# A change to a kernel

A Trainium2 kernel in raw Bass. Each change is traced through the code before it is run; then its result is given, and at the end why.

## The inputs

From the reference program:

~~~python
D_MODEL = 1024
BATCH = 1
SEQ = 512
DEPTH = 2
DEC_BATCH = 8
DEC_SEQ = 1
PAST_LEN = 2048
PAGE_SIZE = 128
PLE_DIM = 256
N_MIXERS = 2
N_A = (DEPTH + 1) // 2
N_B = DEPTH // 2
EPS = 1e-6
ML_HEADS = 4
ML_DV = D_MODEL // ML_HEADS
ML_DK = ML_DV // 2
ML_CHUNK = 64
ML_HK = ML_HEADS * ML_DK
ML_IN = 2 * ML_HK + 2 * D_MODEL + 2 * ML_HEADS
FORGET_BIAS = 3.0
SW_HEADS = 16
SW_KV_HEADS = 4
SW_HD = D_MODEL // SW_HEADS
SW_GROUP = SW_HEADS // SW_KV_HEADS
WINDOW = 128
SW_BLOCK = WINDOW
SW_IN = (SW_HEADS + 2 * SW_KV_HEADS) * SW_HD
ROPE_THETA = 10000.0
D_FF = 2816
CONV_W = 3
kernel_name = "hybrid_mlstm_swa_convffn_decode_step"
_drawn_inputs = setup_inputs
def setup_inputs(seed: int = 0) -> dict:
    key = jax.random.key(seed)
    ks = iter(jax.random.split(key, 32))
    def nrm(shape, scale=1.0):
        return jax.random.normal(next(ks), shape, jnp.float32) * scale
    nbuf = min(WINDOW, PAST_LEN)
    D = D_MODEL
    return {
        "x_prompt": nrm((BATCH, SEQ, D)),
        "x_sample": nrm((DEC_BATCH, DEC_SEQ, D)),
        "p_prompt": nrm((DEPTH, BATCH, SEQ, PLE_DIM)),
        "p_sample": nrm((DEPTH, DEC_BATCH, DEC_SEQ, PLE_DIM)),
        "state_mlstm_C": nrm((N_A, DEC_BATCH, ML_HEADS, ML_DK, ML_DV)),
        "state_mlstm_n": nrm((N_A, DEC_BATCH, ML_HEADS, ML_DK)),
        "state_mlstm_m": nrm((N_A, DEC_BATCH, ML_HEADS)),
        "cache_swa_k": nrm((N_B, DEC_BATCH, nbuf, SW_KV_HEADS, SW_HD)),
        "cache_swa_v": nrm((N_B, DEC_BATCH, nbuf, SW_KV_HEADS, SW_HD)),
        "state_conv": nrm((DEPTH, DEC_BATCH, CONV_W - 1, 2 * D_FF)),
        "g_pre_mix": 1.0 + nrm((DEPTH, D), 0.02),
        "g_post_mix": 1.0 + nrm((DEPTH, D), 0.02),
        "g_pre_ffn": 1.0 + nrm((DEPTH, D), 0.02),
        "g_post_ffn": 1.0 + nrm((DEPTH, D), 0.02),
        "g_ple": 1.0 + nrm((DEPTH, D), 0.02),
        "ml_w_in": nrm((N_A, D, ML_IN), D ** -0.5),
        "ml_b_gate": nrm((N_A, 2 * ML_HEADS), 0.1) + jnp.repeat(jnp.array([0.0, FORGET_BIAS], jnp.float32), ML_HEADS),
        "ml_w_out": nrm((N_A, D, D), D ** -0.5),
        "sw_w_in": nrm((N_B, D, SW_IN), D ** -0.5),
        "sw_sinks": nrm((N_B, SW_HEADS), 0.5),
        "sw_w_out": nrm((N_B, SW_HEADS * SW_HD, D), (SW_HEADS * SW_HD) ** -0.5),
        "ffn_w_up": nrm((DEPTH, D, 2 * D_FF), D ** -0.5),
        "ffn_conv_w": nrm((DEPTH, CONV_W, 2 * D_FF), CONV_W ** -0.5),
        "ffn_conv_b": nrm((DEPTH, 2 * D_FF), 0.02),
        "ffn_w_down": nrm((DEPTH, D_FF, D), D_FF ** -0.5),
        "ple_w_proj": nrm((DEPTH, PLE_DIM, D), PLE_DIM ** -0.5),
        "ple_w_gate": nrm((DEPTH, D, D), D ** -0.5),
    }
def setup_inputs(seed=0):
    import zlib
    import numpy as np
    out = dict(_drawn_inputs(seed))
    spreads = {}
    factors = {'g_post_ffn': 3.377, 'g_ple': 200.0, 'sw_sinks': 8.0}
    for name, (base, spread) in spreads.items():
        noise = np.random.default_rng([zlib.crc32(name.encode()), seed]).standard_normal(out[name].shape)
        drawn = base * np.exp(spread * noise) if base else spread * noise
        out[name] = __import__('jax').numpy.asarray(drawn.astype(out[name].dtype))
    for name, factor in factors.items():
        out[name] = (out[name] * factor).astype(out[name].dtype)
    return out
~~~

## The kernel

This version passes the check below. Parts that the changes do not touch are left out, as marked.

~~~python
from contextlib import ExitStack
import concourse.bass as bass
from concourse import mybir
F32 = mybir.dt.float32
F32R = mybir.dt.float32r
BF16 = mybir.dt.bfloat16
ALU = mybir.AluOpType
ACT = mybir.ActivationFunctionType
AXX = mybir.AxisListType.X
P = 128
D = 1024
KT = D // P
SEQ, DEC = 512, 8
T = SEQ + DEC
HT = T // 2
NL = 2
EPS = 1e-6
NH, DV = 4, 256
DK_SCALE = float(P) ** -0.5
NB = SEQ // P
HD = 64
NKV, NG = 4, 4
NQ = NKV * NG
QK_SCALE = float(HD) ** -0.5
PAST, WINDOW, THETA = 2048, 128, 10000.0
# ... lines 26 to 90 left out
G_PRE_MIX, G_POST_MIX, G_PRE_FFN, G_POST_FFN, G_PLE = range(5)
C_IDENT, C_ONES, C_CAUSAL, C_BAND = 0, P, 2 * P, 3 * P
C_SEL = 5 * P
# ... lines 94 to 99 stand in the diff
    def __init__(self, eng, sem):
        self.eng, self.sem, self.n = eng, sem, 0
    def did(self, ins):
        ins.then_inc(self.sem, 1)
        self.n += 1
    def link(self, ins):
        self.did(ins)
        self.eng.wait_ge(self.sem, self.n)
def build(nc, g):
    with ExitStack() as ctx:
# ... lines 110 to 124 left out
        def sem(name):
            return ctx.enter_context(nc.semaphore(name))
# ... lines 127 to 145 left out
        cv = sb("cv", [P, T])
# ... lines 147 to 159 left out
        ident = const[:, C_IDENT:C_IDENT + P]
# ... lines 161 to 163 left out
        sel = const[0:NH, C_SEL:C_SEL + NH * P].rearrange("k (h m) -> k h m", h=NH)
# ... lines 165 to 210 left out
        state = [cv[:, 0:DV + 1], cv[:, DV + 1:2 * (DV + 1)], state2[:]]
# ... lines 212 to 215 left out
        erow = u[0:NH, 1, 0:SEQ]
# ... lines 217 to 219 left out
        srow = ml("srow", [NH, 3, DEC])
# ... lines 221 to 230 left out
        sw = Region(low_at)
        vs = sw("vs", [P, 2, T])
        vst = sw("vst", [P, NB, NKV * HD])
        assert sw.top <= arena
        att = at("att", [P, KT, T], xL_at)
        sw = Region(xH_at)
        soft_early = sw("soft_early", [P, 2, 4, 2 * P + 1])
        softT_early = sw("softT_early", [P, 2, 2, 3 * P])
        assert sw.top <= xL_at
        sw = Region(arena + size([P, KT, T]))
        soft_late = sw("soft_late", [P, 2, 4, 2 * P + 1])
        softT_late = sw("softT_late", [P, 2, 2, 3 * P])
        assert sw.top <= after_px
        sw = Region(after_px)
        y_sw = at("y_sw", [P, KT, T], arena)
        qk = sw("qk", [P, 2 + KT, T])
# ... lines 247 to 249 left out
        assert sw.top >= em.top
        vc_at = extra_at + (NEXTRA - 1) * 2 * KT * P * 4
        kc = sw("kc", [P, DEC, 2, WINDOW + 1])
# ... lines 253 to 259 stand in the diff
        spreadB = sw("spreadB", [P, P], BF16)
        bandB = sw("bandB", [P, NQ // 2, 2, 2, HD + 1], BF16)
        maskedB = sw("maskedB", [P, HD], BF16)
        partsB = sw("partsB", [P, 3, NQ // 2], BF16)
        sm = sw("sm", [P, 2, 2, 4])
# ... lines 265 to 271 stand in the diff
        s_const, s_x, s_gain, s_gb = sem("const_in"), sem("x_in"), sem("gain_in"), sem("gate_bias_in")
        s_raw = [sem(f"weights_in{k}") for k in range(NRING + NEXTRA)]
        s_high, s_low = sem("weights_high"), sem("weights_low")
        s_x_mid, s_const_rest = sem("x_middle_in"), sem("const_rest_in")
# ... lines 276 to 294 left out
        s_st, s_nabs, s_ln, s_rows, s_rexp = (sem("state_in"), sem("gate_abs"), sem("gate_ln"),
                                              sem("rows_ready"), sem("rows_exp"))
        s_cols, s_dml, s_wcol, s_bcr = sem("cols_ready"), sem("col_shift"), sem("wcol_ready"), sem("cols_read")
# ... lines 298 to 310 left out
        s_swc, s_qz, s_rot, s_rotr, s_swk, s_rope = (sem("window_in"), sem("qpad_zero"), sem("rotated"),
                                                    sem("rot_read"), sem("consts_rounded"), sem("rope_done"))
        s_vt, s_vtr, s_qp, s_sps, s_sz, s_se = (sem("v_turned"), sem("v_turn_read"), sem("qpad_ready"),
# ... lines 314 to 319 stand in the diff
        STORED_L0 = 9
        block = ctx.enter_context(nc.Block())
        def tokens(q):
# ... lines 323 to 331 left out
        def bank(stage, c):
            if stage[:2] == "up":
                return side if c == 2 else tile[c % 2 if c < SPLIT else (c + 1) % 2]
            if stage[:4] == "down":
                return tile[(c + 1) % 2]
            if stage[:3] == "ple":
                return side if c == 2 else tile[(c + 1) % 2 if c < SPLIT else c % 2]
            if stage == "kv":
                return side if c == 2 else tile[c % 2 if c < SPLIT else (c + 1) % 2]
            if stage == "qkv" and c == 0:
                return side
# ... lines 343 to 349 left out
        def p_bank(j):
            return (side, tile[0])[j % 2]
        def first_key(gi):
            return HD if gi % 4 == 0 else 0
        def soft_of(gi):
# ... lines 355 to 360 stand in the diff
            n = (KT * q + c) % 4
            return tile[n // 2][:, n % 2, 0:HT]
        @block.sync
        def _(sp):
# ... lines 365 to 372 left out
            def load(stage, k):
# ... lines 374 to 393 left out
                if stage == "sout" and k == KT - 1:
                    sp.wait_ge(s_spv, 1)
                sp.dma_start(raw[SLOT[c]][:, 0:DEPTHK[stage] * P], g.weights[stage][k]).then_inc(s_raw[SLOT[c]], 16)
            for stage in ORDER:
                for k in range(2 if stage == "kv" else 0, COUNT[stage]):
                    load(stage, k)
                    if stage == "kv" and k == 2:
                        sp.dma_start(const[:, C_CAUSAL:], g.const[:, C_CAUSAL:]).then_inc(s_const_rest, 16)
# ... lines 402 to 408 left out
        def update(k):
            return cv[:, k % 2 * HT:(k % 2 + 1) * HT]
        def band_and_sinks(pool):
            made = Chain(pool, s_made)
            pool.wait_ge(s_const_rest, 16)
            made.did(nc.gpsimd.memset(bandB[:], 0.0))
            made.did(nc.gpsimd.memset(maskedB[:], 0.0))
            made.link(nc.gpsimd.tensor_copy(spreadB[:], band[:, 0:P]))
            made.did(nc.gpsimd.memset(maskedB[0:HD, :], NEG))
            pool.wait_ge(s_swc, 16 * 3)
            value = sinks[:, 0:NQ // 2]
# ... lines 420 to 469 left out
        def _(pool):
# ... lines 471 to 484 left out
            pool.dma_start(g.v_s[0:WINDOW - 1], g.vc_in[1:WINDOW]).then_inc(s_out, 16)
# ... lines 486 to 529 left out
            for layer in range(NL):
# ... lines 531 to 542 left out
                if layer == 0:
                    pool.wait_ge(s_mm, CHUNK0["ple0"] + 1 + NEXTRA)
                    nc.gpsimd.memset(qpad[:], 0.0).then_inc(s_qz, 1)
                    for dst, src in ((sinks[:], g.sinks), (cos_t[:], g.cos_t), (sin_t[:], g.sin_t)):
                        pool.dma_start(dst, src).then_inc(s_swc, 16)
                    band_and_sinks(pool)
                    pool.wait_ge(s_rope, 2 + KT)
                    pool.dma_start(g.k_p, qk[:, 0:2, SEQ - WINDOW:SEQ]).then_inc(s_out, 16)
                    pool.dma_start(g.v_p, vs[:, :, SEQ - WINDOW:SEQ]).then_inc(s_out, 16)
                    pool.wait_ge(s_qp, 1)
                    pool.dma_start(g.k_s, kc[:, :, :, 1:WINDOW + 1]).then_inc(s_out, 16)
                    pool.wait_ge(s_vtr, 3)
                    pool.dma_start(g.v_s[WINDOW - 1], vnew[:]).then_inc(s_out, 16)
# ... lines 556 to 559 left out
        def _(act):
# ... lines 561 to 569 left out
            def root(stage, q, dst):
                act.wait_ge(s_ss, SUM[stage, q])
                nc.scalar.activation(dst[:, tokens(q)], sums[:, q, 0:HT], ACT.Sqrt, bias=eps[:, 0:1],
                                     scale=1.0 / D).then_inc(s_root, 1)
            def pre_root(stage, q):
                act.wait_ge(s_squ, KT + PREROOT[stage, q])
                nc.scalar.activation(rstd[:, tokens(q)], sums[:, q, 0:HT], ACT.Sqrt, bias=eps[:, 0:1],
                                     scale=1.0 / (32 * D)).then_inc(s_rootp, 1)
            def group_sums(stage, q):
                act.wait_ge(s_psum, PREROOT[stage, q])
                nc.scalar.activation(square(stage, q, 0), sums[:, q, 0:HT], ACT.Copy).then_inc(s_psumr, 1)
# ... lines 581 to 602 left out
            def first_high(half):
                act.wait_ge(s_raw[0] if half else s_raw0, 16)
                part = slice(half * KT // 2 * P, (half + 1) * KT // 2 * P)
                nc.scalar.activation(wH[0][:, part], raw[0][:, part], ACT.Copy).then_inc(s_high if half else s_high0, 1)
# ... lines 607 to 636 left out
            nc.scalar.activation(erow, brow[:], ACT.Exp, scale=-1.0).then_inc(s_rexp, 1)
            nc.scalar.activation(srow[:], srow[:], ACT.Exp).then_inc(s_rexp, 1)
            def decays(n):
# ... lines 640 to 646 left out
                for j in range(NB):
                    block = slice(j * P, j * P + P)
                    last = nc.scalar.activation(prob[:, n % 2, block], cg[:, block], ACT.Exp, bias=acol[:, j, n:n + 1])
                last.then_inc(s_expd, 1)
# ... lines 651 to 692 left out
            def feed_forward(layer, mixer, y, beside):
# ... lines 694 to 734 left out
                def hid_high(p):
                    act.wait_ge(s_gated, FT * layer + p + 1)
                    nc.scalar.activation(touch[:], eps[:], ACT.Copy)
                    nc.scalar.activation(hidH[:, p, :], cv[:], ACT.Copy).then_inc(s_hh, 1)
# ... lines 739 to 858 left out
            def exps(gi):
# ... lines 860 to 864 left out
                for c in range(4):
                    last = nc.scalar.activation(
                        soft_of(gi)[:, c, w.start + HD * (c % 2):w.stop + HD * (c % 2)], tile[k][:, c // 2, :].rearrange("p (c s) -> p c s", c=2)[:, c % 2, w],
                        ACT.Exp, bias=sm[:, k, 0, c:c + 1], accum_out=sm[:, k, 1, c:c + 1])
                last.then_inc(s_soft, 1)
            def turn_read(gi):
# ... lines 871 to 874 left out
                nc.scalar.activation(softT_of(gi)[:, 0, n], side[:, 0, n], ACT.Copy).then_inc(s_tua, 1)
# ... lines 876 to 940 left out
        def _(pe):
# ... lines 942 to 974 left out
            def square_group(stage, q, part):
                pe.wait_ge(s_sq, SQ0[stage] + KT * q + 4 * part + 4)
                if part == 0:
                    pe.wait_ge(s_root, ROOT[POST[stage], q])
                for j in range(4):
                    mm = nc.tensor.matmul(sums[32 * j:32 * j + 32, q, 0:HT], ones[:, 0:32], square(stage, q, 4 * part + j),
                                          start=(part == 0), stop=(part == 1), skip_group_check=True)
                if part:
                    mm.then_inc(s_psum, 1)
            def square_sum(stage, q):
                pe.wait_ge(s_psumr, PREROOT[stage, q])
                nc.tensor.matmul(sums[:, q, 0:HT], ones, square(stage, q, 0), start=True, stop=True).then_inc(s_squ, 1)
            def y_sum(stage, q):
# ... lines 988 to 993 left out
                nc.tensor.matmul(sums[:, q, 0:HT], ones, acc[:, tokens(q)], start=True, stop=False)
                pe.wait_ge(s_yr, YREAD0[stage] + (KT * (q + 1) if stage[:4] != "down" else KT + q))
                nc.tensor.matmul(sums[:, q, 0:HT], ones, sq[:, (KT - 1) % 2, tokens(q)], start=False, stop=True
# ... lines 997 to 1012 left out
            for q in range(2):
                for k in range(KT):
                    j = k % 4
                    mm = nc.tensor.matmul(sums[32 * j:32 * j + 32, q, 0:HT], ones[:, 0:32], squares[:, k, tokens(q)],
                                          start=(k < 4), stop=(k >= 4), skip_group_check=True)
# ... lines 1018 to 1020 left out
            for q in range(2):
                mm = nc.tensor.matmul(sums[:, q, 0:HT], ones, acc[:, tokens(q)], start=True, stop=True)
# ... lines 1023 to 1029 left out
            def turn_tile(i):
                if i >= 2:
                    pe.wait_ge(s_trd if i % 2 == 0 else s_tra, i // 2)
                if i >= 4 and i % 4 == 0:
                    pe.wait_ge(s_tsr, i // 4)
                nc.tensor.transpose(sums[0:DEC, 0, (i % 4) * P:(i % 4 + 1) * P], kvq[:, i, SEQ:T], ident)
# ... lines 1036 to 1054 stand in the diff
                    mm = nc.tensor.matmul(sums[32 * n:32 * n + DEC, 1, 0:DV], qmask[:, b % 2, n, :],
                                          cring[:, b % 2, n, :], start=b == 0, stop=b == DEC - 1,
                                          skip_group_check=True)
                mm.then_inc(s_snum, 1)
            def sample_products(b):
# ... lines 1060 to 1064 left out
                for n in range(NH):
                    mm = nc.tensor.matmul(side[:, n // 2, (n % 2) * DV:(n % 2 + 1) * DV], kst[:, n, :],
# ... lines 1067 to 1070 left out
            for c in range(COUNT["qo"]):
# ... lines 1072 to 1074 left out
                if c < NH:
                    def turning(k):
                        if c == 0 and k == 1:
# ... lines 1078 to 1089 stand in the diff
                if n >= 2:
                    pe.wait_ge(s_prob, n - 1)
                for j in range(NB):
# ... lines 1093 to 1117 left out
            def turn_numerators(n):
                pe.wait_ge(s_nr, NB * (n + 1))
                pe.wait_ge(s_afin, n + 1)
                for half in range(2):
                    for b in range(NB):
                        mm = nc.tensor.transpose(side[:, half, b * P:b * P + P],
                                                 ytok[n % 2][:, b, half * P:half * P + P], ident)
# ... lines 1125 to 1132 left out
            for half in range(2):
                mm = nc.tensor.transpose(side[:, 1, half * P:half * P + STOK], stok[:, half * P:half * P + P],
                                         ident[0:STOK, 0:STOK])
# ... lines 1136 to 1138 left out
            nc.tensor.matmul(side[:, 0, 0:NH * DEC], ones, ntmp[:, 0].rearrange("p n b -> p (n b)"),
# ... lines 1140 to 1211 left out
            def feed_forward(layer, mixer, beside):
# ... lines 1213 to 1244 left out
                for k0 in range(KT - 1):
                    for part in range(2):
                        c = d0 + 2 * k0 + part
                        if k0 == 0:
                            pe.wait_ge(s_hid, FT * layer + (part + 1) * DKH)
# ... lines 1250 to 1325 left out
            def window_scores(gi):
# ... lines 1327 to 1335 left out
                for e in range(2):
                    for half in range(2):
# ... lines 1338 to 1340 left out
                        at0 = 1 if e == 0 and n > 0 else 0
                        nc.tensor.matmul(banks[half][:, e, at0 + 2 * HD - HD * m + k0:at0 + 3 * HD], queries[r, gp, m * P:m * P + P],
                                         qk[r, gp // 2, k0:HD * m + HD], start=e == 0, stop=False,
                                         skip_group_check=True)
                for half in range(2):
                    added = bandB[:, 2 * gp + half, :, :, :]
                    if n == 0:
                        nc.tensor.matmul(banks[half][:, 0, HD:2 * HD], spreadB[:], maskedB[:],
                                         start=False, stop=False, skip_group_check=True)
                        mm = nc.tensor.matmul(banks[half][:, :, 2 * HD:3 * HD + 1], spreadB[:],
                                              added[:, 1, 1, :].unsqueeze(1).to_broadcast([P, 2, HD + 1]),
                                              start=False, stop=True, skip_group_check=True)
                    else:
                        mm = nc.tensor.matmul(banks[half].rearrange("p c (b s) -> p c b s", b=2)[:, :, :, 0:HD + 1],
                                              spreadB[:], added, start=False, stop=True, skip_group_check=True)
                mm.then_inc(s_score, 1)
            def turn(gi):
# ... lines 1358 to 1366 left out
                for half in range(2):
                    earlier, later = soft[:, 2 * half, :], soft[:, 2 * half + 1, :]
                    nc.tensor.transpose(side[:, half, 2 * P:3 * P], later[:, P:2 * P], ident)
                    if gi % 4 == 0:
                        mm = nc.tensor.transpose(side[:, half, P:2 * P], earlier[:, P:2 * P], ident)
                    else:
                        nc.tensor.transpose(side[:, half, 0:P], earlier[:, 1:1 + P], ident)
                        nc.tensor.matmul(side[:, half, P:2 * P], later[:, 0:P], ident, is_transpose=True,
                                         start=True, stop=False, skip_group_check=True)
                        mm = nc.tensor.matmul(side[:, half, P:2 * P], earlier[:, 1 + P:1 + 2 * P], ident, is_transpose=True,
                                              start=False, stop=True, skip_group_check=True)
                mm.then_inc(s_tu, 1)
            def weigh(gi):
                gp, n = divmod(gi, 4)
# ... lines 1381 to 1387 left out
                outs = [[sums[HD * half:HD * half + HD, e, 0:P] for e in range(2)] for half in range(2)]
                lower, upper = slice(0, HD), slice(HD, P)
                for half in range(2):
                    nc.tensor.matmul(outs[half][1], vst[:, n, heads[half]], softT_of(gi)[:, half, 2 * P:3 * P],
                                     start=True, stop=n == 0, skip_group_check=True)
                if n > 0:
                    for half in range(2):
                        nc.tensor.matmul(outs[half][0], vst[:, n - 1, heads[half]], softT_of(gi)[:, half, 0:P],
                                         start=True, stop=False, skip_group_check=True)
                for half in range(2):
                    mm = nc.tensor.matmul(outs[half][0], vst[lower, n, heads[half]], softT_of(gi)[lower, half, P:2 * P],
                                          start=n == 0, stop=True, skip_group_check=True)
                if n > 0:
                    for half in range(2):
                        mm = nc.tensor.matmul(outs[half][1], vst[upper, n - 1, heads[half]],
                                              softT_of(gi)[upper, half, P:2 * P],
                                              start=False, stop=True, skip_group_check=True)
                mm.then_inc(s_pv, 1)
            def sample_scores(c0, c1):
# ... lines 1407 to 1414 stand in the diff
                pe.wait_ge(s_spn, 2)
                nc.tensor.transpose(side[:, 0, 0:P], sp[:, 0:P], ident)
                nc.tensor.matmul(side[:, 0, P:2 * P], ones, spd, start=True, stop=True).then_inc(s_spt, 1)
# ... lines 1418 to 1427 stand in the diff
                        pe.wait_ge(s_xr, XSET["qkv"] + k + 1)
                        mm = product(CHUNK0["qkv"] + c, k, (pxH, pxL), k, bank("qkv", c), k == 0, k == KT - 1)
                    if k1 == KT:
# ... lines 1431 to 1439 left out
                for q in range(2):
                    mm = nc.tensor.matmul(sums[:, q, 0:HT], ones, acc[:, tokens(q)], start=True, stop=True)
# ... lines 1442 to 1475 left out
            weigh(groups - 1)
            def samples_beside(c):
                if c == 1:
# ... lines 1479 to 1484 stand in the diff
            chain = Chain(dve, s_dve)
            def low(stage, k):
                c = CHUNK0[stage] + k
# ... lines 1488 to 1491 left out
            def one_over(stage, q, dst):
                dve.wait_ge(s_root, ROOT[stage, q])
                chain.link(nc.vector.reciprocal(dst, dst))
            def pre_one_over(stage, q):
                dve.wait_ge(s_rootp, PREROOT[stage, q])
                chain.link(nc.vector.reciprocal(rstd[:, tokens(q)], rstd[:, tokens(q)]))
# ... lines 1498 to 1503 left out
            def residual(post, pre, y, layer, g_post, g_pre):
                def step(k, q):
# ... lines 1506 to 1512 left out
                    if 1 <= k <= KT:
                        dve.wait_ge(s_update, n + k)
                        nc.vector.tensor_tensor(h[:, k - 1, tokens(q)], h[:, k - 1, tokens(q)], update(k - 1), ALU.add
# ... lines 1516 to 1533 left out
            def add_unit(stage, c, q):
                dve.wait_ge(s_yr, YREAD0[stage] + KT * q + c + 1)
                dve.wait_ge(s_acc, ACC0[stage] + 1 + (KT - 1) * q + c)
                nc.vector.tensor_tensor(acc[:, tokens(q)], acc[:, tokens(q)], sq[:, c % 2, tokens(q)], ALU.add
# ... lines 1538 to 1540 left out
            def first_low(half):
                dve.wait_ge(s_high if half else s_high0, 1)
                part = slice(half * KT // 2 * P, (half + 1) * KT // 2 * P)
                nc.vector.tensor_tensor(wL[0][:, part], raw[0][:, part], wH[0][:, part].bitcast(F32), ALU.subtract
# ... lines 1545 to 1562 left out
            nc.vector.tensor_copy(halves(acc[:]), sums[:, :, 0:HT]).then_inc(s_partr, 1)
# ... lines 1564 to 1585 left out
            def shift_rows():
# ... lines 1587 to 1593 left out
                nc.vector.tensor_scalar(srow[:, 2, :], mout[:, 1:], -1.0, None, ALU.mult).then_inc(s_rows, 1)
# ... lines 1595 to 1607 left out
            def gate_columns():
                dve.wait_ge(s_cols, 1)
                chain.did(nc.vector.tensor_copy(acol[:].rearrange("p b n -> p (b n)"), sums[:, 1, 0:16]))
                chain.did(nc.vector.tensor_copy(wscol[:], sums[0:DEC, 1, 16:16 + NH]))
                chain.did(nc.vector.tensor_copy(ecol[:].rearrange("p b n -> p (b n)"), sums[:, 1, 160:160 + NB * NH]))
                chain.link(nc.vector.tensor_copy(sbc[:].rearrange("p n a b -> p (n a b)"), sums[:, 1, 32:128]))
            def column_shifts():
                dve.wait_ge(s_mspread, 16 * NH)
                for n in range(NH):
                    nc.vector.tensor_tensor(wcol[:, 0:NB, n], acol[:, :, n], ends(n), ALU.subtract)
                    last = nc.vector.tensor_tensor(wcol[:, NB:, n], ends(n)[:, 0:NB - 1], ends(n)[:, 1:NB], ALU.subtract)
                last.then_inc(s_dml, 1)
            def turn_read(i):
# ... lines 1621 to 1624 left out
                if i % 4 == 3:
                    dst = (ktoks, vtoks, vtoks)[i // 4][:].rearrange("b n d -> b (n d)")
                    c = (i // 8) * 512
                    nc.vector.tensor_copy(dst[:, c:c + 512], sums[0:DEC, 0, :]).then_inc(s_tsr, 1)
# ... lines 1629 to 1650 left out
            def new_memory(b):
# ... lines 1652 to 1660 left out
                for n in range(NH):
                    last = nc.vector.scalar_tensor_tensor(
                        out=cring[:, b % 2, n, :], in0=cring[:, b % 2, n, :], scalar=sbc[:, n, 0, b:b + 1],
                        in1=side[:, n // 2, (n % 2) * DV:(n % 2 + 1) * DV], op0=ALU.mult, op1=ALU.add)
                last.then_inc(s_cnew, 1)
# ... lines 1666 to 1674 left out
            def states(n, j0=0, j1=NB):
                for j in range(j0, j1):
# ... lines 1677 to 1680 left out
                    else:
                        dve.wait_ge(s_state, NB * n + j)
                        step = nc.vector.scalar_tensor_tensor(out=after, in0=state[j - 1], scalar=wcol[:, NB + j - 1, n:n + 1],
                                                              in1=num_bank(j), op0=ALU.mult, op1=ALU.add)
                    step.then_inc(s_state, 1)
            def denominators(n, pairs=(0, 1)):
                for i in pairs:
                    dve.wait_ge(s_num, NB * n + 2 * i + 2)
                    at0 = NB * (n % 2) + 2 * i
                    r = rden[:, at0:at0 + 2]
                    total = pair(i)[:, :, DV]
                    chain.link(nc.vector.scalar_tensor_tensor(out=r, in0=total, scalar=-1.0, in1=ecol[:, 2 * i:2 * i + 2, n],
                                                              op0=ALU.mult, op1=ALU.max))
                    chain.link(nc.vector.tensor_tensor(r, total, r, ALU.max))
                    nc.vector.reciprocal(r, r).then_inc(s_den, 1)
            def gated(n):
                dve.wait_ge(s_numt, n + 1)
                for half in range(2):
                    o = kvq[:, NH + 2 * n + half, 0:SEQ]
                    last = nc.vector.tensor_tensor(o, side[:, half, :], o, ALU.mult)
                last.then_inc(s_afin, 1)
# ... lines 1702 to 1705 left out
            dve.wait_ge(s_const_rest, 16)
            for c in range(COUNT["qo"]):
                if c < NH:
                    for i in range(3 * c, 3 * c + 3):
                        turn_read(i)
# ... lines 1711 to 1719 stand in the diff
                if c == 3:
                    mask(0)
                if c == 4:
# ... lines 1723 to 1730 left out
            nc.vector.tensor_copy(stok[:], sums[0:STOK, 1, 0:DV]).then_inc(s_stok, 1)
# ... lines 1732 to 1734 left out
            chain.link(nc.vector.tensor_tensor(ntmp[:, 0], kvq[:, 0:NH, SEQ:T], wnew, ALU.mult))
            chain.link(nc.vector.tensor_tensor(nst[:], nst[:], ntmp[:, 0], ALU.add))
            nc.vector.tensor_tensor(ntmp[:, 0], nst[:], kvq[:, 3 * NH:4 * NH, SEQ:T], ALU.mult).then_inc(s_prod, 1)
            def sample_outputs():
                dve.wait_ge(s_qns, 1)
                flat_rs = rs[:].rearrange("p n b -> p (n b)")
                nc.vector.tensor_scalar(flat_rs, side[:, 0, 0:NH * DEC], 1.0, None, ALU.mult).then_inc(s_qnr, 1)
                dve.wait_ge(s_qnr, 1)
                chain.link(nc.vector.scalar_tensor_tensor(out=flat_rs, in0=flat_rs, scalar=-1.0, in1=flat_rs,
                                                          op0=ALU.mult, op1=ALU.max))
                chain.link(nc.vector.tensor_tensor(rs[:], rs[:], sbc[:, :, 2, :], ALU.max))
                chain.link(nc.vector.reciprocal(rs[:], rs[:]))
                dve.wait_ge(s_st_t, 1)
                for half in range(2):
                    chain.did(nc.vector.tensor_tensor(
                        stmp[:, :, half, :],
                        side[:, 1, half * P:half * P + P].rearrange("p (n x) -> p n x", n=NH)[:, :, 0:DEC],
# ... lines 1752 to 1778 left out
            def feed_forward(layer, mixer, y, beside):
# ... lines 1780 to 1829 left out
                def conv(c):
# ... lines 1831 to 1835 left out
                    nc.vector.scalar_tensor_tensor(out=dst[:, 0:SEQ], in0=ur[:, 1:SEQ + 1], scalar=taps[:, r, 1:2],
                                                   in1=dst[:, 0:SEQ], op0=ALU.mult, op1=ALU.add).then_inc(s_c1, 1)
# ... lines 1838 to 1840 left out
                    nc.vector.scalar_tensor_tensor(out=dst[:, 0:SEQ], in0=ur[:, 0:SEQ], scalar=taps[:, r, 0:1],
                                                   in1=dst[:, 0:SEQ], op0=ALU.mult, op1=ALU.add).then_inc(s_cc, 1)
                    if r:
                        dve.wait_ge(s_silu, FT * layer + c // 2 + 1)
                        dve.wait_ge(s_cc, UP * layer + c + 1)
                        nc.vector.tensor_tensor(cv[:], cg[:], cv[:], ALU.mult).then_inc(s_gated, 1)
# ... lines 1847 to 1859 left out
                for c in range(COUNT[down] - 2):
# ... lines 1861 to 1864 left out
                    if c % 2:
# ... lines 1866 to 1868 left out
                        nc.vector.tensor_tensor(acc[:], acc[:], sq[:, k % 2, :], ALU.add).then_inc(s_acc, 1)
# ... lines 1870 to 1893 left out
                last = layer + 1 == NL
                if not last:
                    clear_acc()
                def embed_square(c):
                    dve.wait_ge(s_psq, c + 1)
                    dve.wait_ge(s_acc, ACC0["qkv"] + c + 1)
                    nc.vector.tensor_tensor(acc[:], acc[:], sq[:, c % 2, :], ALU.add).then_inc(s_acc, 1)
                def gated_sum(c):
# ... lines 1902 to 1905 left out
                    nc.vector.tensor_tensor(cv[:], sg[c % 4], pwo[:, c, :], ALU.mult).then_inc(s_side, 1)
                    dve.wait_ge(s_side, KT * layer + c + 1)
                    nc.vector.tensor_tensor(h[:, c, :], h[:, c, :], cv[:], ALU.add).then_inc(s_h, 1)
# ... lines 1909 to 1916 left out
                def last_chunk():
                    n, c = KT * (layer + 1), KT - 1
                    dve.wait_ge(s_h, n - 1)
                    for q in range(2):
# ... lines 1921 to 1927 left out
                        nc.vector.tensor_tensor(cv[:, tokens(q)], sg[3][:, tokens(q)], pwo[:, c, tokens(q)], ALU.mult
                                                ).then_inc(s_side, 1)
                        dve.wait_ge(s_side, n + q)
                        nc.vector.tensor_tensor(h[:, c, tokens(q)], h[:, c, tokens(q)], cv[:, tokens(q)], ALU.add
# ... lines 1932 to 1942 left out
                if not last:
# ... lines 1944 to 1947 left out
                if last:
# ... lines 1949 to 1956 left out
            chain.link(nc.vector.tensor_scalar(sst[:, 7:8], sinks[:, NQ // 2:NQ // 2 + 1], -1.0, None, ALU.mult))
            def rope_products(t):
# ... lines 1959 to 1962 left out
                nc.vector.tensor_tensor(cv[:], rotated[:, t % 2, :], sin_t[:], ALU.mult).then_inc(s_rotr, 1)
            def rope_sum(t):
                dve.wait_ge(s_rotr, t - 1)
                if t < 4:
                    last = nc.vector.tensor_tensor(qk[:, t - 2, :], cg[:], cv[:], ALU.add)
                else:
                    gp, i = divmod(t - 4, 2)
                    nc.vector.tensor_tensor(sample_pairs[:, gp, DEC * i:DEC * i + DEC], cg[:, SEQ:T], cv[:, SEQ:T], ALU.add)
                    last = nc.vector.tensor_tensor(
                        queries[:, gp, :].rearrange("p (m i q) -> p m i q", i=2, q=HD)[:, :, i, :],
                        cg[:, 0:SEQ].rearrange("p (m q) -> p m q", q=HD), cv[:, 0:SEQ].rearrange("p (m q) -> p m q", q=HD),
                        ALU.add)
                last.then_inc(s_rope, 1)
# ... lines 1976 to 1978 left out
            def turned_values():
                for i in range(2):
                    dve.wait_ge(s_vt, i + 1)
                    nc.vector.tensor_copy(vst[:, :, i * P:i * P + P], side[:, i, :].rearrange("p (b c) -> p b c", b=NB)
                                          ).then_inc(s_vtr, 1)
                dve.wait_ge(s_vt, 3)
                nc.vector.tensor_copy(vnew[:], sums[0:DEC, 0, 0:2 * P]).then_inc(s_vtr, 1)
            def sample_queries():
                dve.wait_ge(s_rope, 2 + KT)
# ... lines 1988 to 2000 stand in the diff
            c4 = cv[:, 0:P].rearrange("p (b g e) -> p b g e", b=DEC, g=2)
            def sample_shift():
                dve.wait_ge(s_sps, 1)
                chain.link(nc.vector.tensor_reduce(sst[:, 0:1], tile[0][:, 1, 0:WINDOW + 1], AXX, ALU.max, negate=True))
                chain.link(nc.vector.tensor_tensor(sst[:, 1:2], sst[:, 0:1], nsink, ALU.min))
                nc.vector.tensor_tensor(sst[:, 2:3], sst[:, 1:2], nsink, ALU.subtract).then_inc(s_sz, 1)
            def sample_normalise():
                dve.wait_ge(s_se, 2)
                chain.link(nc.vector.tensor_tensor(sst[:, 5:6], sst[:, 3:4], sst[:, 4:5], ALU.add))
                chain.link(nc.vector.reciprocal(sst[:, 6:7], sst[:, 5:6]))
                nc.vector.tensor_scalar(sp, sp, sst[:, 6:7], None, ALU.mult).then_inc(s_spn, 1)
                dve.wait_ge(s_spn, 1)
# ... lines 2013 to 2028 stand in the diff
                        last = nc.vector.tensor_copy(att[r, 4 * G:4 * G + 4, SEQ:T],
                                                     c4[r, :, G, 4 * half:4 * half + 4].rearrange("p b j -> p j b"))
                last.then_inc(s_satt, 1)
# ... lines 2032 to 2040 left out
            def normalise(gi):
# ... lines 2042 to 2044 left out
                chain.link(nc.vector.reciprocal(sm[:, k, 1, :], sm[:, k, 1, :]))
                for c in range(4):
                    at0 = HD if c % 2 else 1 if gi % 4 else 0
                    keys = soft_of(gi)[:, c, at0 + lo:at0 + 3 * HD]
                    last = nc.vector.tensor_scalar(keys, keys, sm[:, k, 1, c:c + 1], None, ALU.mult)
                last.then_inc(s_norm, 1)
            def turn_read(gi):
# ... lines 2052 to 2055 left out
                nc.vector.tensor_copy(softT_of(gi)[:, 1, n], side[:, 1, n]).then_inc(s_tud, 1)
# ... lines 2057 to 2061 left out
            def sample_steps(c):
                if c == 0:
                    sample_normalise()
# ... lines 2065 to 2070 stand in the diff
                    nc.vector.tensor_tensor(xL[:, :, SEQ:T], att[:, :, SEQ:T], xH[:, :, SEQ:T].bitcast(F32), ALU.subtract
                                            ).then_inc(s_xr, 1)
            for c in range(COUNT["qkv"]):
# ... lines 2074 to 2135 left out
    half = HD // 2
# ... lines 2137 to 2230 left out
~~~

## The check

Each version is built for the chip and then run in the instruction-level simulator with its race detector on. The run must end, and the outputs must be finite and agree with the reference within bounds. A version can fail by a data race, a semaphore race, a deadlock, NaN or inf, wrong values, a read of memory that it has not written, or a refusal by the build. The simulator fills memory that was never written with NaN and refuses most reads of bytes that still belong to an earlier tile. The race detector takes semaphore waits and drains, with what follows from them, as order. Queue order serves between TensorE's matmuls and transposes, except in the row-tile case below; on another engine it does not order a compute instruction's write after an earlier compute instruction's read, whatever the distance. It also counts as data races, when nothing orders them, two engines on one PSUM bank and 32-partition quadrant, reads included; two matmuls from different row tiles of one tiling mode into one bank and quadrant; and two Pool instructions in which different Q7 cores both read or both write the same 16 partitions, the cores being counted from each operand's start partition. A wait on an engine's compute instruction covers its earlier compute instructions. Most reads of SBUF or PSUM bytes last written under another tensor's name are refused, padding included.

## Change 1, to the kernel above

~~~diff
--- before.py
+++ after.py
@@ -94,6 +94,7 @@
 C_THREE = C_SEL + NH * P
 C_EYE = C_THREE + DEC
 C_ALL = C_EYE + DEC * DEC
+SSTEP = 40
 STACK = 64 + DEC
 STOK = 32 * (NH - 1) + DEC
 class Chain:
@@ -253,7 +254,7 @@
         vc = at("vc", [P, DEC, NKV * HD], vc_at)
         cos_t = sw("cos_t", [P, T])
         sin_t = sw("sin_t", [P, T])
-        qpad = sw("qpad", [P, DEC * (2 * P + NQ)])
+        qpad = sw("qpad", [P, NQ + DEC * 2 * SSTEP])
         vnew = sw("vnew", [DEC, NKV * HD])
         sinks = sw("sinks", [P, NQ // 2 + 4])
         rest = sw("rest", [P, NQ // 2])
@@ -265,7 +266,7 @@
         assert sw.top <= vc_at
         sp = u[:, 0, 2:3 + WINDOW]
         spd = u[:, 0, 4 + WINDOW:4 + WINDOW + P]
-        spT = u[:, 1, 2:2 + 2 * P]
+        sprow = u[:, 1, 2:2 + P]
         tile = [psum(f"tile{k}", [P, 2, 512]) for k in range(2)]
         sums = psum("sums", [P, 2, 512])
         side = psum("side", [P, 2, 512])
@@ -314,6 +315,7 @@
                                                sem("sample_scores"), sem("sample_shift"), sem("sample_exp"))
         s_spn, s_spt, s_sptr, s_spv, s_satt = (sem("sample_soft"), sem("sample_turned"), sem("sample_turn_read"),
                                               sem("sample_pv"), sem("sample_att"))
+        s_spw, s_sprow = sem("sample_pv_rows"), sem("sample_pv_rows_read")
         s_z, s_soft, s_norm, s_tu, s_tua, s_tud, s_pv, s_or = (
             sem("shift_ready"), sem("soft_exp"), sem("soft_ready"), sem("soft_turned"),
             sem("soft_read_act"), sem("soft_read_dve"), sem("pv_done"), sem("att_read"))
@@ -355,6 +357,11 @@
             return (soft_early if gi < BESIDE else soft_late)[:, gi % 2]
         def softT_of(gi):
             return (softT_early if gi < BESIDE else softT_late)[:, gi % 2]
+        def sample_block(b, G):
+            at0 = NQ + (2 * b + G) * SSTEP - NQ * (b % 2) - NQ // 2 * G
+            return qpad[:, at0:at0 + 32]
+        def sample_columns():
+            return qpad[:, NQ:].rearrange("p (c m) -> p c m", m=SSTEP)
         def turned(gi):
             return P if gi % 4 == 0 else 0
         def unit_bank(c, q):
@@ -1036,19 +1043,20 @@
                 for b in range(NB):
                     mm = nc.tensor.transpose(side[:, i % 2, b * P:b * P + P], kvq[:, i, b * P:b * P + P], ident)
                 mm.then_inc(s_turn, 1)
-            def gate_columns():
-                pe.wait_ge(s_rexp, 2)
-                pe.wait_ge(s_const_rest, 16)
-                for b in range(NB):
-                    nc.tensor.matmul(sums[:, 1, NH * b:NH * b + NH], cv[0:NH, b * P:b * P + P], ident[0:NH, 0:NH],
-                                     start=True, stop=True)
-                    nc.tensor.matmul(sums[:, 1, 160 + NH * b:160 + NH * b + NH], erow[:, b * P:b * P + P],
-                                     ident[0:NH, 0:NH], start=True, stop=True)
-                nc.tensor.matmul(sums[0:DEC, 1, 16:16 + NH], srow[:, 1, :], ident[0:NH, 0:NH], start=True, stop=True)
-                for n in range(NH):
-                    mm = nc.tensor.matmul(sums[:, 1, 32 + 24 * n:56 + 24 * n], sel[:, n, :],
-                                          srow[:].rearrange("k a b -> k (a b)"), start=True, stop=True)
-                mm.then_inc(s_cols, 1)
+            def gate_columns(part):
+                if part == 0:
+                    pe.wait_ge(s_rexp, 2)
+                    pe.wait_ge(s_const_rest, 16)
+                b = part
+                nc.tensor.matmul(sums[:, 1, NH * b:NH * b + NH], cv[0:NH, b * P:b * P + P], ident[0:NH, 0:NH],
+                                 start=True, stop=True)
+                nc.tensor.matmul(sums[:, 1, 160 + NH * b:160 + NH * b + NH], erow[:, b * P:b * P + P],
+                                 ident[0:NH, 0:NH], start=True, stop=True)
+                mm = nc.tensor.matmul(sums[:, 1, 32 + 24 * b:56 + 24 * b], sel[:, b, :],
+                                      srow[:].rearrange("k a b -> k (a b)"), start=True, stop=True)
+                if part == NB - 1:
+                    mm = nc.tensor.matmul(sums[0:DEC, 1, 16:16 + NH], srow[:, 1, :], ident[0:NH, 0:NH], start=True, stop=True)
+                    mm.then_inc(s_cols, 1)
             def memory_query(b):
                 pe.wait_ge(s_cnew, b + 1)
                 for n in range(NH):
@@ -1078,12 +1086,12 @@
                             pe.wait_ge(s_read, READ0["qo"])
                         if k in (1, 3, 5):
                             turn_tile(3 * c + k // 2)
+                        if c == 1 and k % 2 == 0:
+                            gate_columns(k // 2)
                     chunk("qo", c, X, between=turning)
                 else:
                     chunk("qo", c, X)
                     sample_products(c - NH)
-                if c == 0:
-                    gate_columns()
             def scores(n):
                 if n == 0:
                     pe.wait_ge(s_read, READ0["mout"] - 1)
@@ -1407,8 +1415,10 @@
                 pe.wait_ge(s_qp, 1)
                 pe.wait_ge(s_soft, 4 * NB - 1)
                 for c in range(c0, c1):
-                    mm = nc.tensor.matmul(tile[0][:, 1, 0:WINDOW + 1], qpad[:, c * P:c * P + P], kc[:, c // 2, c % 2, :],
-                                          start=(c == 0), stop=(c == 2 * DEC - 1), skip_group_check=True)
+                    t, j = divmod(c, 4)
+                    b, G = 2 * j + t // 2, t % 2
+                    mm = nc.tensor.matmul(tile[0][32 * j:32 * j + 32, 1, 0:WINDOW + 1], sample_block(b, G), kc[:, b, G, :],
+                                          start=t == 0, stop=t == 3, skip_group_check=True)
                 if c1 == 2 * DEC:
                     mm.then_inc(s_sps, 1)
             def sample_turn():
@@ -1418,10 +1428,14 @@
             def sample_weigh():
                 pe.wait_ge(s_sptr, 1)
                 for c in range(2 * DEC):
-                    b, G = divmod(c, 2)
-                    mm = nc.tensor.matmul(side[:, 1, c * 8:c * 8 + 8], vc[:, b, G * P:G * P + P],
-                                          spT[:, b * NQ + G * 8:b * NQ + G * 8 + 8], start=True, stop=True)
-                mm.then_inc(s_spv, 1)
+                    t, j = divmod(c, 4)
+                    b, G = 2 * j + t // 2, t % 2
+                    mm = nc.tensor.matmul(side[32 * j:32 * j + 32, 1, 0:P], sample_block(b, G), vc[:, b, G * P:G * P + P],
+                                          start=t == 0, stop=t == 3, skip_group_check=True)
+                mm.then_inc(s_spw, 1)
+            def sample_weighed_turn():
+                pe.wait_ge(s_sprow, 1)
+                nc.tensor.transpose(side[:, 1, P:2 * P], sprow, ident).then_inc(s_spv, 1)
             def first_chunks():
                 def tiles(c, k0, k1):
                     for k in range(k0, k1):
@@ -1479,6 +1493,8 @@
                     sample_turn()
                 if c == 2:
                     sample_weigh()
+                if c == 3:
+                    sample_weighed_turn()
             feed_forward(1, "sout", samples_beside)
         @block.vector
         def _(dve):
@@ -1711,9 +1727,8 @@
                 scaled_read("qo", c, kvq[:, c + 3 * NH if c < NH else c, :], scale=DK_SCALE if c < NH else 1.0)
                 if c < COUNT["qo"] - 1:
                     low(*ahead("qo", c + 2))
-                if c == 0:
+                if c == 1:
                     gate_columns()
-                if c == 1:
                     stack_keys()
                 if c in (2, 3):
                     stack_values(c - 2)
@@ -1988,13 +2003,12 @@
                 dve.wait_ge(s_qz, 1)
                 dve.wait_ge(s_cache, 16 * 2)
                 nc.vector.tensor_copy(kc[:, :, :, WINDOW], qk[:, 0:2, SEQ:T].rearrange("p g b -> p b g"))
-                by_sample = qpad[:].rearrange("p (b m) -> p b m", b=DEC)
+                by_sample = sample_columns().rearrange("p (b g) m -> p b g m", g=2)
                 for G in range(2):
                     for half in range(2):
                         r = slice(HD * half, HD * half + HD)
-                        c0 = G * (P + 8) + half * 4
                         last = nc.vector.tensor_copy(
-                            by_sample[r, :, c0:c0 + 4].rearrange("p b (g i) -> p b g i", i=2),
+                            by_sample[r, :, G, half * 4:half * 4 + 4].rearrange("p b (g i) -> p b g i", i=2),
                             sample_pairs[r, 2 * G:2 * G + 2, :].rearrange("p g (i b) -> p b g i", i=2))
                 last.then_inc(s_qp, 1)
             nsink = sst[:, 7:8]
@@ -2013,16 +2027,19 @@
                 nc.vector.tensor_scalar(spd, ident, sp[:, WINDOW:WINDOW + 1], None, ALU.mult).then_inc(s_spn, 1)
             def sample_turn_read():
                 dve.wait_ge(s_spt, 1)
-                nc.vector.tensor_copy(spT, side[:, 0, 0:2 * P]).then_inc(s_sptr, 1)
-                dve.wait_ge(s_sptr, 1)
+                nc.vector.tensor_copy(sample_columns()[:, :, 0:NQ // 2], side[:, 0, 0:P].rearrange("p (c m) -> p c m", m=NQ // 2)
+                                      ).then_inc(s_sptr, 1)
                 for G in range(2):
                     chain.did(nc.vector.tensor_tensor(
-                        c4[:, :, G, :], spT[:, P:2 * P].rearrange("p (b g e) -> p b g e", b=DEC, g=2)[:, :, G, :],
+                        c4[:, :, G, :], side[:, 0, P:2 * P].rearrange("p (b g e) -> p b g e", b=DEC, g=2)[:, :, G, :],
                         vs[:, G, SEQ:T].unsqueeze(2).to_broadcast([P, DEC, 8]), ALU.mult))
                 dve.wait_ge(s_dve, chain.n)
+            def sample_rows_read():
+                dve.wait_ge(s_spw, 1)
+                nc.vector.tensor_copy(sprow, side[:, 1, 0:P]).then_inc(s_sprow, 1)
             def sample_attention():
                 dve.wait_ge(s_spv, 1)
-                chain.link(nc.vector.tensor_tensor(cv[:, 0:P], cv[:, 0:P], side[:, 1, 0:P], ALU.add))
+                chain.link(nc.vector.tensor_tensor(cv[:, 0:P], cv[:, 0:P], side[:, 1, P:2 * P], ALU.add))
                 for half in range(2):
                     r = slice(HD * half, HD * half + HD)
                     for G in range(2):
@@ -2065,6 +2082,8 @@
                 if c == 2:
                     sample_turn_read()
                 if c == 3:
+                    sample_rows_read()
+                if c == 4:
                     sample_attention()
                 if c == 5:
                     dve.wait_ge(s_xh, XSET["sout"] + KT + 1)
~~~

### Trace

1. Hunks in order.
 - `SSTEP = 40` is added.
 - `qpad` goes from 8·272 = 2176 to 16 + 640 = 656 columns. Later `sw` tensors move down.
 - `spT` becomes `sprow`, 128 columns of `u`.
 - `s_spw` and `s_sprow` are new semaphores.
 - `sample_block` and `sample_columns` are new views of `qpad`.
 - PE `gate_columns` is cut into four parts inside qo chunk 1 (`sums` bank 1, `s_cols`).
 - `sample_scores` writes `tile[0]` bank 1 by quadrant.
 - `sample_weigh` writes `side` bank 1 by quadrant, and `sample_weighed_turn` is added at c == 3.
 - DVE `gate_columns` moves to c == 1.
 - The query scatter, `sample_turn_read`, `sample_rows_read` and `sample_attention` change. The last moves to c == 4.

2. Do the `qpad` windows isolate one block? Data of (b,G) starts at 16+(2b+G)·40 and is 8 wide. The window begins 16(b%2)+8G earlier and is 32 wide.
 - b=0,G=0: window 16..47, data 16..23.
 - b=0,G=1: window 48..79, data 56..63. The previous data ends at 23.
 - b=1,G=1: data at 136, window 112..143. The previous data (b=1,G=0) is 96..103 and the next starts at 176.
 - b=7,G=1: data at 616, window 592..623, inside 656. The previous data is 576..583.
 
 Every window holds its own eight columns and zeros from `nc.gpsimd.memset(qpad[:], 0.0)`.

3. Are the output rows right? c=0: t=0,j=0 gives b=0,G=0. c=6: t=1,j=2 gives b=4,G=1, row 64+8 = 72 = 16·4+8. c=15: t=3,j=3 gives b=7,G=1, row 96+24 = 120. In general the row is 16b+8G. The old form had blocks of P columns with data at 272b+136G, offset 16b+8G from 128c. The row order is the same, and all 16 pairs occur once.

4. PSUM bits in `sample_scores`: `start=t==0` holds for c=0..3, one per quadrant. The PSUM page of the Trainium skill says that the clear covers the bank times the quadrants written, so quadrant j's start leaves the others alone. Later trips t=1..3 add. All operands have K=128, so there is one row tile and only column tiles differ. `mm.then_inc(s_sps, 1)` on c=15 covers the earlier matmuls, and all 128 rows are written before `tensor_reduce`.

5. The query scatter: `by_sample[r, :, G, half*4:half*4+4]` has shape 64×8×4, split (g i), matching the source 64×8×2×2. Partitions 0..63 fill columns 0..3 and 64..127 fill 4..7; the other half stays zero. The contraction over the 128 partitions therefore selects the right KV head.

6. Reuse of `qpad` for probabilities: `tensor_copy(sample_columns()[:, :, 0:NQ // 2], side[:, 0, 0:P]...)` writes 16×8 columns on all partitions, over every query value. Could the scores matmuls still read it? DVE first waits `s_spt`, incremented on PE after `sample_scores` had to finish for `s_sps`. The write follows the reads. The gaps stay zero. PE `sample_weigh` waits `s_sptr`, so it reads the new data.

7. The c4 products now read `side[:, 0, P:2*P]` after `s_sptr` is posted. May PE overwrite or collide? `sample_weigh` writes bank 1, whereas these reads are in bank 0. `dve.wait_ge(s_dve, chain.n)` finishes them before `sample_rows_read` can post `s_sprow`, and PE waits on that at c == 3. Between steps 2 and 3 the sout units use `unit_bank`, in `tile`, as far as printed. Each `tensor_tensor` has one PSUM input only, and `vs` is in SBUF.

8. `sample_weigh`: lhsT is probT [keys, 32], rhs `vc[:, b, G*P:G*P+P]` [keys, dims], output [32 rows, 128 dims]. Four trips per quadrant add only zeros outside their rows. `s_spw` is on the last. DVE copies to `sprow`, all 128 partitions written, then PE waits `s_sprow` and transposes into bank 1 columns 128..255, giving [dims, rows 16b+8G+e]. The old products had exactly that order. `sample_attention` waits `s_spv` and reads `P:2 * P`. No write to bank 1 meets a read of it.

9. Is there a cycle in the new handshake? PE step 2 needs DVE step 2's `s_sptr`, DVE step 3 needs PE step 2's `s_spw`, PE step 3 needs DVE step 3's `s_sprow`, DVE step 4 needs PE step 3's `s_spv`. This moves forward in both queues. The sync queue waits `s_spv` before the load of sout k = 7, needed well after c == 3. That wait also protects `vc` and now `qpad`, read by the same matmuls. The ACT consumer of `s_satt` is left out; DVE's own wait for the result stays at c == 5, after step 4.

10. The moved tensors: those after `qpad` move down 6080 bytes, under the old `qpad` end or under their former neighbours. Their DMA writers stand after the Pool wait `CHUNK0["ple0"] + 1 + NEXTRA`, which guarded the same range for the memset. `assert sw.top <= vc_at` only gets easier. Exact neighbours are left out. `cv`, holding c4, stays in use one step longer; the printed `update` users come in the residual, after the mixer.

11. PE `gate_columns`: k=0,2,4,6 gives parts 0..3. Part 0 writes columns 0..3, 160..163 and 32..55. Part 3 writes 12..15, 172..175 and 104..127, then 16..19, then `s_cols`. Union: 0..19, 32..127, 160..175, all that DVE reads. NB = NH = 4 makes `sel[:, b, :]` complete. Each is single-shot with start, so a cleared bit harms nothing. All have K=4 at partition 0, one row tile. The turn tiles go to bank 0. Whether `between` is called at k=0 is in left-out lines.

12. DVE side: at c=1 `turn_read(3..5)` and the chunk read come first, then `gate_columns` waits `s_cols`. PE posts it within chunk 1 and needs, among others, `s_rexp` and turn reads, of which DVE has already passed its own. `stack_keys` still follows, and the last copy's `link` makes `wscol` ready. `memory_query` overwrites bank 1 only after `s_cnew`, from `new_memory`, later in DVE order. Sources `cv[0:NH]`, `erow` and `srow` are read later than before; printed overwriters such as `states` need later score products. An ACT wait on the columns inside its c=0 work would make a cycle, but those lines are left out.

13. Weighing: indices, bits and handshakes all close. The riskiest new access is the late read of `side[:, 0, P:2*P]` after `s_sptr`, closed by `dve.wait_ge(s_dve, chain.n)` ahead of `s_sprow`. The remaining doubt is in unseen ACT waits and the `between` hook, where a deadlock would be the likeliest fault. The forecast is a pass.

Verdict before the run: it passes the check (chance of passing: 79 in 100).

### Result

The version failed with a data race.

~~~text
RaceCondition: Single-core race (core 0)
WRITE(qpad_151) without proper synchronization with prior op WRITE(wL4_88) which is DVE instruction #995, but this WRITE is only synchronized with DVE instructions through #994.
Prior Instruction I-15888 : DVE TensorTensor wait:S[weights_high]>=120 out=[dt.float32r@wL4_88_set:[[1024, 128], [1, 1024]]] in=[dt.float32@raw4_89_set:[[1024, 128], [1, 1024]], dt.float32@wH4_87_set:[[1024, 128], [1, 1024]]] op=AluOpType.subtract  update:S[weights_low]++1
Current Instruction I-15893 : DVE TensorCopy wait:S[sample_turned]>=1 out=[dt.float32@qpad_151_set+16:[[656, 128], [40, 16], [1, 8]]] in=[dt.float32@side_set:[[1024, 128], [1, 128]]]  update:S[sample_turn_read]++1
~~~

## Trying a fix

The current write, I-15893, is `sample_turn_read`'s copy into `qpad` from column 16. It is synchronized through DVE #994, while the prior write, I-15888, the low part of a weight chunk in `wL4`, is #995. The two share bytes: `qpad` lies over weight buffers that are reloaded during sout. Formerly `qpad` was last read by `sample_scores`, and the probabilities went to `spT` in `u`. The change reuses `qpad` at sout step 2, after that reload. Step 6 checked only the score reads.

A wait would only let probabilities overwrite weights; they need another home. After `s_spt`, `sp` and `spd` in `u` are dead, and `spT` stood there too: zero columns 2..329 of both rows and place each G's blocks in its row. `sprow` may overwrite them after `s_spw`. The sync wait guarding `vc` likewise needs only `s_spw`, the last `vc` read.

~~~diff
--- before.py
+++ after.py
@@ -361,4 +361,7 @@
             at0 = NQ + (2 * b + G) * SSTEP - NQ * (b % 2) - NQ // 2 * G
             return qpad[:, at0:at0 + 32]
+        def prob_block(b, G):
+            at0 = 10 + b * SSTEP - NQ * (b % 2) - NQ // 2 * G
+            return u[:, G, at0:at0 + 32]
         def sample_columns():
             return qpad[:, NQ:].rearrange("p (c m) -> p c m", m=SSTEP)
@@ -400,5 +403,5 @@
                     sp.wait_ge(s_out, 16 * STORED_L0)
                 if stage == "sout" and k == KT - 1:
-                    sp.wait_ge(s_spv, 1)
+                    sp.wait_ge(s_spw, 1)
                 sp.dma_start(raw[SLOT[c]][:, 0:DEPTHK[stage] * P], g.weights[stage][k]).then_inc(s_raw[SLOT[c]], 16)
             for stage in ORDER:
@@ -1431,5 +1434,5 @@
                     t, j = divmod(c, 4)
                     b, G = 2 * j + t // 2, t % 2
-                    mm = nc.tensor.matmul(side[32 * j:32 * j + 32, 1, 0:P], sample_block(b, G), vc[:, b, G * P:G * P + P],
+                    mm = nc.tensor.matmul(side[32 * j:32 * j + 32, 1, 0:P], prob_block(b, G), vc[:, b, G * P:G * P + P],
                                           start=t == 0, stop=t == 3, skip_group_check=True)
                 mm.then_inc(s_spw, 1)
@@ -2028,5 +2031,8 @@
             def sample_turn_read():
                 dve.wait_ge(s_spt, 1)
-                nc.vector.tensor_copy(sample_columns()[:, :, 0:NQ // 2], side[:, 0, 0:P].rearrange("p (c m) -> p c m", m=NQ // 2)
+                chain.link(nc.vector.memset(u[:, 0:2, 2:10 + DEC * SSTEP], 0.0))
+                probs = u[:, 0:2, 10:10 + DEC * SSTEP].rearrange("p g (b m) -> p b g m", m=SSTEP)
+                nc.vector.tensor_copy(probs[:, :, :, 0:NQ // 2],
+                                      side[:, 0, 0:P].rearrange("p (b g m) -> p b g m", g=2, m=NQ // 2)
                                       ).then_inc(s_sptr, 1)
                 for G in range(2):
~~~

`qpad` is no longer touched after the scores. Each 32-column window in `u` holds only its own eight columns: data stand 40 apart, windows reach at most 24 either side, and the last ends at column 305. The linked memset orders zeros before the copy. Risks are the unseen users of `u` beyond the old `spT` columns, and a second overlap among the tensors that moved behind `qpad`. The earlier `vc` wait lowers the deadlock risk. Chance of passing: 80 in 100.

The patched version passed the check.

The patched version passed, so the run confirms that the late use of `qpad` was the fault and shows no second one; it was not run on a chip. It cures: the probabilities no longer share bytes with the weights. It gives up the reuse of `qpad` as probability storage and adds a linked memset. No run tested the `s_spw` wait alone. That `u` is free beyond the old `spT` columns was a guess at left-out lines.

## Why change 1 failed

A buffer lent by the weight stream may be used only until the slot is refilled. Before the change, the scores' reads were the last use of `qpad`, and the later probabilities stood in `u`, so no use of `qpad` came after the refill. The lines that place `wL4` are left out; the message shows that it shares bytes with `qpad`. A chip would likely compute wrong values too, since the copy into `qpad` stands behind the `wL4` write in the DVE queue (not run).

The trace in hindsight. Step 9 went wrong: "That wait also protects `vc` and now `qpad`". The wait applies only to `if stage == "sout" and k == KT - 1`. `vc_at = extra_at + (NEXTRA - 1) * ...` puts `vc` in the last extra slot, and `assert sw.top <= vc_at` keeps `qpad` below it. The Pool wait on `CHUNK0["ple0"] + 1 + NEXTRA` before `memset(qpad[:], 0.0)` already hinted that `qpad` borrows earlier extra slots. Nothing printed holds their loads until `s_spv`.

Step 6 assumed "The gaps stay zero" without asking who owns the bytes later. Step 8 rested on it: "add only zeros outside their rows" fails where the padding holds weight data. Step 10 checked the start of the borrowed range's life and not its end. Step 13 then ranked a `side` read as the riskiest access. The window, row and 6080-byte counts of steps 2, 3 and 10 recount correctly.

To carry over. When a change reuses a buffer after its old last read, and that buffer borrows slots that are reloaded, find which reload each guarding wait delays and check that the buffer's own slot is among them.
